# A change to a kernel

A Trainium2 kernel in raw Bass. Each change is traced through the code before it is run; then its result is given, and at the end why.

## The inputs

From the reference program:

~~~python
D_MODEL = 2048
BATCH = 1
SEQ = 256
DEPTH = 1
CHUNK = 64
MLSTM_HEADS = 8
MLSTM_WIDTH = D_MODEL
MLSTM_HEAD_DIM = MLSTM_WIDTH // MLSTM_HEADS
QK_CONV_WIDTH = 4
POOL_GROUPS = 4
POOL_WIDTH = D_MODEL // 2
POOL_GROUP_DIM = POOL_WIDTH // POOL_GROUPS
POOL_WINDOWS = (2, 4, 8, 16)
RMS_EPS = 1e-6
IN_SPLITS = (MLSTM_WIDTH, MLSTM_WIDTH, MLSTM_WIDTH, MLSTM_WIDTH, MLSTM_WIDTH,
             MLSTM_HEADS, MLSTM_HEADS, POOL_WIDTH, POOL_WIDTH, D_MODEL, D_MODEL)
IN_WIDTH = 5 * MLSTM_WIDTH + 2 * MLSTM_HEADS + 2 * POOL_WIDTH + 2 * D_MODEL
N_META = 16
D_MIX = D_MODEL
Q_BLOCK = 128
ROPE_THETA = 10000.0
A_HEADS = 8
A_QK_DIM = 64
A_V_DIM = 2 * A_QK_DIM
A_WIDTH = A_HEADS * A_V_DIM
B_HEADS = 8
B_Q_LORA = 512
B_KV_LORA = 256
B_NOPE = 128
B_ROPE = 64
B_V_DIM = 128
B_WIDTH = B_HEADS * B_V_DIM
A_Q_COLS = A_HEADS * 2 * A_QK_DIM
A_K_COLS = A_HEADS * 2 * A_QK_DIM
A_V_COLS = A_WIDTH
A_G_COLS = A_WIDTH
B_CQ_COLS = B_Q_LORA
B_CKV_COLS = B_KV_LORA
def setup_inputs(seed=0):
    out = dict(first_inputs(seed))
    for name, value in second_inputs(seed + 1).items():
        if name != "x":
            out[name + "_2"] = value
    return out
def setup_inputs(seed=0):
    import zlib
    import numpy as np
    out = dict(_drawn_inputs(seed))
    spreads = {}
    factors = {'mlstm_i_bias': 64.0,
     'qk_conv_b': 8.0,
     'mlstm_norm_w': 2.725,
     'attn_norm_w_2': 6.274,
     'diff_lambda_2': 2.871,
     'diff_subln_w_2': 32.357,
     'mla_q_norm_w_2': 8.0,
     'mla_kv_norm_w_2': 8.0,
     'final_norm_w_2': 8.195}
    for name, (base, spread) in spreads.items():
        noise = np.random.default_rng([zlib.crc32(name.encode()), seed]).standard_normal(out[name].shape)
        drawn = base * np.exp(spread * noise) if base else spread * noise
        out[name] = jnp.asarray(drawn.astype(out[name].dtype))
    for name, factor in factors.items():
        out[name] = (out[name] * factor).astype(out[name].dtype)
    return out
~~~

## The kernel

This version passes the check below. Parts that the changes do not touch are left out, as marked.

~~~python
import math
import numpy as np
import concourse.bass as bass
from concourse import mybir
F32 = mybir.dt.float32
F32R = mybir.dt.float32r
ACT = mybir.ActivationFunctionType
ALU = mybir.AluOpType
AX = mybir.AxisListType
P = 128
D = 2048
S = 256
META = 16
L2 = S + META
KC = D // P
TOK = S // P
H = 8
HD = D // H
VW = HD + 1
EPS = 1e-6
LAM0 = 0.8 - 0.6 * math.exp(-0.3 * 0)
MLA_SCALE = (128 + 64) ** -0.5
COLS = 512
SLOT_KC = 2
# ... lines 25 to 27 left out
GROUP = KC // SLOT_KC
# ... lines 29 to 45 left out
def slots_of(kind):
    return N_SLOTS.get(kind, GROUP)
def first_slots():
    at, out = 0, {}
    for name, kinds, times in STAGES:
        out[name] = at
        at += times * sum(map(slots_of, kinds))
    return out, at
FIRST, SLOTS = first_slots()
GATE_W = 32 + H
SLOT_W = 1088
RAMP = [4 * min(kc, 4) for kc in range(KC + 1)]
AHEAD, AT_HEAD = 64, 4
# ... lines 59 to 72 stand in the diff
        last = of
    return out
# ... lines 75 to 81 stand in the diff
    return n // RING if isinstance(n, int) else (n - r) // RING
def align(n):
# ... lines 84 to 90 left out
SMALL, SMALL_W = packed((
# ... lines 92 to 96 left out
CONST, CONST_W = packed((
    ("ones", 128), ("dmask", S), ("inv", 64), ("rel", KEYS),
    ("slope", 8), ("cos", L2), ("sin", L2), ("rot", 128)))
def build_program(nc, ctx, x, meta, w_stream, w_gates, pool_w, small_in, const_in, post_w, final_w, out):
    mrow_dram = nc.dram_tensor("bound_rows", (H, S), F32, kind="Internal").ap()
    x1_dram = nc.dram_tensor("x1_kept", (P, TOK, D), F32, kind="Internal").ap()
    BASE = 16512
    R_X, R_C, R_Y, R_Z, R_V, R_T = 51200, 86016, 118784, 152064, 168704, 185088
# ... lines 105 to 107 left out
    raw = [sb(f"raw{r}", [P, SLOT_KC, COLS], F32, r * KB4) for r in range(RING)]
    wh_at = [sb(f"wh{r}", [P, SLOT_W], F32R, RING * KB4 + r * 4 * SLOT_W) for r in range(RING)]
# ... lines 110 to 117 stand in the diff
        return lambda kc: t[:, kc * S + RAMP[kc]:(kc + 1) * S + RAMP[kc]]
    def headed(head, t):
# ... lines 120 to 122 left out
    def four(t, i):
        return t[:, bass.ds(i * 4, 4), :]
    def plain(t):
        return lambda kc: t[:, kc, :]
# ... lines 127 to 134 left out
    xn = sb("xn", [P, TOK, D], F32, R_Y)
# ... lines 136 to 166 left out
    stat = sb("stat", [P, 144], F32, T4)
    x2h = sb("x2h", [P, KC, L2], F32R, R_X)
    x2l = sb("x2l", [P, KC, L2], F32R, R_X + 17408)
# ... lines 170 to 173 left out
    ak = sb("ak", [P, H, L2], F32, R_C + 8192)
# ... lines 175 to 184 left out
    avt = sb("avt", [P, H, L2], F32, R_Z + 4608)
    gates = sb("gates", [P, KC, S], F32, R_Z)
# ... lines 187 to 205 left out
    ps = nc.alloc_psum_tensor("ps", [P, 8, 512], F32)
    def sm(name, a=0, n=None):
        lo, hi = SMALL[name]
        return small[:, lo + a:lo + a + (n or hi - lo - a)]
    def cn(name, a=0, n=None, p=P):
        lo, hi = CONST[name]
# ... lines 212 to 217 left out
    def r1_over(n, a=0):
        return r1row[:, a:L2].unsqueeze(1).to_broadcast([P, n, L2 - a])
# ... lines 220 to 225 left out
    def sem(name):
        if name not in sems:
            sems[name] = ctx.enter_context(nc.semaphore(name))
        return sems[name]
# ... lines 230 to 232 left out
    slots_done = sem("slots_done")
    s_tile = sem("first_tile_summed")
    psum_free = [sem("psum_free0"), sem("psum_free1")]
# ... lines 236 to 240 left out
        for name, kinds, times in STAGES:
# ... lines 242 to 245 left out
    def pe_group(pe, n, frees, out_at, moving, tiles, tokens, ring=0, kcs=KC, cols=COLS, before=None,
                 chunk=lambda kc: kc, first_tile_early=False, like=None, half=None):
        hi, lo = moving
# ... lines 249 to 251 left out
        for k, turn_of in steps:
# ... lines 253 to 257 left out
            layout = LAYOUTS[(n if like is None else like) + k]
            whr, wlr = slot_view(wh_at[r], layout), slot_view(wl_at[r], layout)
            def free(c, at):
                if k == 0 and c == 0:
                    for s, v, o in frees:
                        if o == at:
# ... lines 264 to 270 stand in the diff
                a, z = kc == 0, kc == kcs - 1
                kc = chunk(kc)
                if tiles:
                    for m in turn_of:
                        o, t = out_at(m), tiles[m]
                        free(c, m)
                        pe.matmul(o, hi(kc)[:, t], whr[:, c, 0:cols], start=a, stop=False)
                        pe.matmul(o, hi(kc)[:, t], wlr[:, c, 0:cols], start=False, stop=False)
                        last = pe.matmul(o, lo(kc)[:, t], whr[:, c, 0:cols], start=False, stop=z)
                else:
# ... lines 281 to 283 left out
                    pe.matmul(out_at(j), whr[:, c, f], hi(kc)[:, tokens], start=st, stop=False,
                              skip_group_check=True)
                    pe.matmul(out_at(j), whr[:, c, f], lo(kc)[:, tokens], start=False, stop=False,
# ... lines 287 to 293 stand in the diff
            elif k == kcs // SLOT_KC - 1:
                last.then_inc(s_tile, 1)
    def turned_chunk(c):
        bank = (4, 6, 2, 4)[c // 4] + c % 4 // 2
# ... lines 298 to 300 left out
    def whole_bank(first, width=COLS):
        return lambda m: ps[:, first + m, 0:width]
# ... lines 303 to 305 left out
        bank = TURNED_BANK[t]
        return ps[:, bank:bank + 2, :].rearrange("p b (j s) -> p (b j) s", j=2)
    s_x, s_small, s_const, s_wg = [sem(f"x_in{c}") for c in range(4)], sem("small_in"), sem("const_in"), sem("wg_in")
# ... lines 309 to 325 left out
    s_out_squares, s_post, s_x_again = sem("out_squares"), sem("post_w_in"), sem("x_again")
    s_out_mean, s_out_rstd, s_x1 = sem("out_mean"), sem("out_rstd"), sem("x1_done")
    s_out = sem("stored")
    s_meta, s_meta_squares, s_meta_mean, s_meta_rstd, s_meta_normed, s_meta_turned, s_meta_kept = (sem("meta_in"), sem("meta_squares"), sem("meta_mean"),
                                                      sem("meta_rstd"), sem("meta_normed"), sem("meta_turned"),
                                                      sem("meta_kept"))
# ... lines 332 to 337 stand in the diff
    s_cks, s_cksum, s_ckm, s_ckr, s_ckd, s_ckb, s_krm, s_ckl, s_kpe = (
        sem("ckv_squares"), sem("ckv_sums"), sem("ckv_mean"), sem("ckv_rstd"), sem("ckv_diagonal"),
# ... lines 340 to 344 left out
    s_gsum, s_gs, s_gate = sem("gate_summed"), sem("gate_sigmoid"), sem("gate_done")
# ... lines 346 to 357 left out
    @block.sync
    def _(sp):
# ... lines 360 to 366 stand in the diff
        sp.dma_start(wg[:, :, :], w_gates).then_inc(s_wg, 16)
        sp.dma_start(const[:, :], const_in).then_inc(s_const, 16)
        with sp.Fori(1, SLOTS // RING) as i:
            for r in range(RING):
                sp.wait_ge(split_done, i * RING + (r - RING + 1))
                sp.dma_start(raw[r][:, :, :], w_stream[bass.ds(i * RING + r, 1), :, :, :].rearrange(
# ... lines 373 to 383 left out
    def _(pe):
# ... lines 385 to 393 left out
        def warm(n):
            for _ in range(n):
                turn(ps[:, 0, 0:P], ident)
        pe.wait_ge(s_small, 16)
        def x_turn(q):
            pe.wait_ge(s_x[q], 2 * 16)
            for m in range(TOK):
# ... lines 401 to 409 stand in the diff
            off = 0
            in_loop = not isinstance(i, int)
            one = 1 if in_loop else i
            for j, kind in enumerate(kinds):
                by_token = kind in token_kinds
                pe_group(pe, FIRST[name] + i * per + off,
                         [(psum_free[j % 2], FIRST_G[name] // 2 + i * (len(kinds) // 2) + j // 2, 0)],
                         whole_bank(2 * (j % 2)) if by_token else half_bank(j % 2), moving[kind],
                         [slice(m * P, (m + 1) * P) for m in range(TOK)] if by_token else None, slice(0, S),
                         kcs=slots_of(kind) * SLOT_KC, like=FIRST[name] + one * per + off,
                         first_tile_early=name == "WO" and not in_loop and (i, j) == (1, 1), before=before and (lambda k, j=j, kind=kind: before(j, kind, k)))
                off += slots_of(kind)
# ... lines 422 to 430 stand in the diff
                pe.matmul(ps[:, 7, 0:S], cn("ones"), diag0[:, :], start=True, stop=True).then_inc(s_r0_spread, 1)
            if j == 0:
                pe.wait_ge(s_x_low, k + 1)
        groups("QK", 0, {"qk": X}, before=x_there)
# ... lines 435 to 526 left out
        def merged_there(i, j, k):
            pe.wait_ge(s_merged, (k * SLOT_KC + SLOT_KC - 1) // 4 + 1)
# ... lines 529 to 539 left out
        pe.wait_ge(psum_free[0], uses[0])
# ... lines 541 to 545 left out
        def x2_there(k):
            if k == 1:
                pe.wait_ge(psum_free[1], uses[1])
                pe.wait_ge(s_x2_low, 2)
# ... lines 550 to 555 left out
            pe.wait_ge(s_x2_low, k + 1)
# ... lines 557 to 655 left out
        def turn_gated(t):
# ... lines 657 to 661 left out
            if t == 2:
                pe.wait_ge(s_gsum, 4)
# ... lines 664 to 670 left out
        def quarter(p, k, odd):
            first = p if isinstance(p, int) else 2
# ... lines 673 to 722 left out
    def run(eng, split, evac, attend, attend_late, breaks):
        prev = None
        for at, (name, kinds, times) in enumerate(STAGES):
# ... lines 726 to 752 left out
            if times > 2:
                first, last = 1 + (name == "OZ"), times - (name == "G")
# ... lines 755 to 760 left out
            elif times == 2:
                body(1, prev)
            prev = (kinds[-1], times - 1, len(kinds) - 1)
    @block.scalar
    def _(act):
        def drain():
            act.drain()
        def split(n, r, layout):
            act.wait_ge(raw_in[r], 16 * slot_turn(n, r) + 16)
# ... lines 770 to 794 stand in the diff
                           accum_out=stat[:, 12 + 4 * m + q:13 + 4 * m + q])
            act.drain()
        def y_squares(q, m):
            act.wait_ge(s_y_summed, 2 * q + m + 1)
            act.activation(sqs[:, :], yn[:, m, q * COLS:(q + 1) * COLS], ACT.Square, scale=D ** -0.5,
                           accum_out=stat[:, 12 + 4 * m + q:13 + 4 * m + q])
            act.drain().then_inc(s_y_squares, 1)
        def evac(kind, k, i, j, done):
            if kind == "qk":
                q = i * 2 + j
                if k == 0:
                    act.wait_ge(psum_free[j], FIRST_G["QK"] // 2 + i + 1)
# ... lines 807 to 818 left out
            if kind == "v" and k == 0:
                act.wait_ge(slots_done, done)
# ... lines 821 to 826 left out
                last.then_inc(psum_free[j], 1)
            if kind == "o" and k == 0:
                act.wait_ge(psum_free[0], FIRST_G["OZ"] // 2 + i + 1)
                act.activation(work[0][:, :, :], work[0][:, :, :], ACT.Sigmoid)
            if kind == "z" and k == 0:
                act.wait_ge(psum_free[1], FIRST_G["OZ"] // 2 + i + 1)
                act.activation(work[1][:, :, :], work[2][:, :, :], ACT.Sigmoid).then_inc(s_z_sigmoid, 1)
            if kind == "zb" and k == 0:
                act.wait_ge(psum_free[1], FIRST_G["UZ"] // 2 + i + 1)
                act.activation(work[1][:, :, :], work[2][:, :, :], ACT.Sigmoid).then_inc(s_zb_sigmoid, 1)
            if kind == "ga" and k == 0:
                act.wait_ge(psum_free[0], FIRST_G["MG"] // 2 + i * 2 + 1)
                act.activation(work[0][:, :, :], work[0][:, :, :], ACT.Sigmoid).then_inc(s_ga, 1)
            if kind == "gb" and k == 0:
                act.wait_ge(psum_free[0], FIRST_G["MG"] // 2 + i * 2 + 2)
                act.activation(work[1][:, :, :], work[1][:, :, :], ACT.Sigmoid).then_inc(s_gb, 1)
            if kind == "wo" and k == 0:
                act.wait_ge(slots_done, done)
# ... lines 845 to 847 left out
                act.drain().then_inc(s_out_squares, 1)
            if kind == "ckv" and k == 0:
                act.wait_ge(slots_done, done)
                act.wait_ge(s_ckv_kept, 1)
                act.activation(sqk[:, :, :], ckvf[:, 0:2, :], ACT.Square).then_inc(s_cks, 1)
            if kind == "cq" and k == 0:
                act.wait_ge(slots_done, done)
# ... lines 855 to 857 left out
                act.drain().then_inc(psum_free[0], 1)
# ... lines 859 to 862 left out
            if kind == "uk" and k == 0:
                act.wait_ge(slots_done, done)
# ... lines 865 to 868 left out
            if kind == "uq" and k == 0:
                act.wait_ge(slots_done, done)
                act.activation(qn[:, 4 * j:4 * j + 4, :], banks(j), ACT.Copy).then_inc(psum_free[j], 1)
            if kind == "ur" and k == 0:
                act.wait_ge(slots_done, done)
                act.activation(work[1][:, :, :], banks(2), ACT.Copy)
                act.drain().then_inc(s_qpr, 1)
            if kind == "uv" and k == 0:
                act.wait_ge(slots_done, done)
# ... lines 878 to 883 left out
            if kind == "g" and k == (1 if isinstance(i, int) and i == 3 else 3):
                act.wait_ge(s_gsum, i + 1)
                wait(act, s_gate, i)
                act.activation(work[0][:, :, :], gates[:, bass.ds(i * 4, 4), :], ACT.Sigmoid).then_inc(s_gs, 1)
# ... lines 888 to 894 left out
        def quarter(p, k, odd, late):
            first = p if isinstance(p, int) else 2
# ... lines 897 to 931 left out
            if k == 3 and here and not late:
# ... lines 933 to 936 left out
                                   accum_out=stat[:, b + 18 + m:b + 19 + m])
                act.drain().then_inc(pair["squares"], 1)
# ... lines 939 to 947 stand in the diff
            if kind == "cq" and k == 3:
                x1_squares(2)
                x1_squares(3)
            if kind == "wo" and i == 0 and j == 0 and k == 4:
                act.wait_ge(s_meta, 16)
                act.wait_ge(s_merged, 4)
                act.activation(metasq[:, :], metan[:, :], ACT.Square, accum_out=stat[0:META, 24:25])
                act.drain().then_inc(s_meta_squares, 1)
            if kind == "ak" and j == 0 and k == 3:
# ... lines 957 to 1003 left out
        def x1_squares(c):
            m, q = c // 2, slice(c % 2 * 1024, c % 2 * 1024 + 1024)
            act.wait_ge(s_x1, 2 * c + 2)
            act.activation(work[0][:, :, :].rearrange("p a s -> p (a s)"), xr[:, m, q], ACT.Square,
                           scale=D ** -0.5, accum_out=stat[:, 44 + c:45 + c])
# ... lines 1009 to 1015 stand in the diff
            out_squares(3, 0)
            act.drain().then_inc(s_out_squares, 1)
            for t in range(LEAD):
                split(n + t, (n + t) % RING, LAYOUTS[n + t])
            act.wait_ge(slots_done, n)
            out_squares(3, 1)
            act.drain().then_inc(s_out_squares, 1)
# ... lines 1023 to 1047 left out
    def _(dve):
        tt, ts, stt = dve.tensor_tensor, dve.tensor_scalar, dve.scalar_tensor_tensor
        def drain():
            dve.drain()
        def split(n, r, layout):
            dve.wait_ge(wh_done, n + 1)
# ... lines 1054 to 1063 stand in the diff
        def x_mean():
            dve.wait_ge(s_x_squares, 4)
            for m in range(TOK):
                ts(stat[:, m:m + 1], stat[:, 4 + 2 * m:5 + 2 * m], stat[:, 5 + 2 * m:6 + 2 * m], EPS,
                   ALU.add, ALU.add).then_inc(s_x_mean, 1)
        def r0_diagonal():
            dve.wait_ge(s_rstd, TOK)
            for m in range(TOK):
                ts(diag0[:, m * P:(m + 1) * P], ident, stat[:, 2 + m:3 + m], None, ALU.mult)
# ... lines 1073 to 1082 stand in the diff
            drain()
            tt(lo, src, hi.bitcast(F32), ALU.subtract).then_inc(s, 1)
        def y_sum(q, m):
            c = slice(q * COLS, (q + 1) * COLS)
            tt(yn[:, m, c], ps[:, 2 * (1 - q % 2) + m, :], x1r[:, m, c], ALU.add).then_inc(s_y_summed, 1)
        def evac(kind, k, i, j, done):
            if kind == "qk":
                q = i * 2 + j
                if k == 0:
                    dve.wait_ge(slots_done, done)
# ... lines 1093 to 1096 left out
                    tt(work[1][:, :, :], banks(j), r0_over(4), ALU.mult).then_inc(psum_free[j], 1)
# ... lines 1098 to 1109 left out
                if k == 5:
                    dve.wait_ge(s_conv_sigmoid, q + 1)
                    tt(qk[:, bass.ds(q * 4, 4), :], work[0][:, :, :], work[1][:, :, :], ALU.mult).then_inc(s_qk, 1)
                    drain()
            if kind == "o" and k == 0:
                dve.wait_ge(slots_done, done)
                tt(work[0][:, :, :], banks(0), r0_over(4), ALU.mult).then_inc(psum_free[0], 1)
            if kind == "z":
                t = work[2]
                if k == 0:
                    dve.wait_ge(slots_done, done)
                    tt(t[:, :, :], banks(1), r0_over(4), ALU.mult).then_inc(psum_free[1], 1)
# ... lines 1122 to 1132 left out
            if kind == "u":
                u = upad
                if k == 0:
                    dve.wait_ge(slots_done, done)
                    dve.wait_ge(s_set, PAD_SET)
                    tt(upad[:, :, META:META + S], banks(0), r0_over(4), ALU.mult).then_inc(psum_free[0], 1)
# ... lines 1139 to 1149 left out
                if k == 3:
# ... lines 1151 to 1157 left out
                    tt(pooled[:, :, 0:16], work[0][:, :, 0:16], u[:, :, META:META + 16], ALU.subtract).then_inc(
                        s_pool, 1)
                    drain()
            if kind == "zb":
                t = work[2]
                if k == 0:
                    dve.wait_ge(slots_done, done)
                    tt(t[:, :, :], banks(1), r0_over(4), ALU.mult).then_inc(psum_free[1], 1)
# ... lines 1166 to 1178 left out
            if kind in ("ga", "gb") and k == 0:
                dve.wait_ge(slots_done, done)
                tt(work[kind == "gb"][:, :, :], banks(0), r0_over(4), ALU.mult).then_inc(psum_free[0], 1)
            if kind == "pa" and k == 0:
                dve.wait_ge(slots_done, done)
                dve.wait_ge(s_ga, i + 1)
                tt(work[2][:, :, :], banks(1), work[0][:, :, :], ALU.mult).then_inc(psum_free[1], 1)
            if kind == "pb":
                if k == 0:
                    dve.wait_ge(slots_done, done)
                    dve.wait_ge(s_gb, i + 1)
                    tt(work[3][:, :, :], banks(1), work[1][:, :, :], ALU.mult).then_inc(psum_free[1], 1)
# ... lines 1191 to 1197 left out
            if kind == "wo" and k == 1:
                q = i * 2 + j
                dve.wait_ge(s_out_squares, q + 1)
                dve.wait_ge(s_post, 16)
                c = slice(q * COLS, (q + 1) * COLS)
                tt(on[:, :, c], ps[:, 2 * j:2 * j + 2, :],
                   postw[:, c].unsqueeze(1).to_broadcast([P, TOK, COLS]), ALU.mult).then_inc(psum_free[j], 1)
            if kind == "cq":
                if k == 3:
                    dve.wait_ge(s_cqs, 1)
                    ts(stat[:, 36:38], stat[:, 36:38], 1.0 / COLS, EPS, ALU.mult, ALU.add).then_inc(s_cqm, 1)
                if k == 5:
                    dve.wait_ge(s_cqr, 1)
                    for m in range(TOK):
                        ts(cqn[:, m, :], cqn[:, m, :], stat[:, 38 + m:39 + m], None, ALU.mult)
                    dve.drain().then_inc(s_cqn, 1)
            if kind == "ckv" and k == 0:
                dve.wait_ge(slots_done, done)
# ... lines 1216 to 1239 stand in the diff
                dve.wait_ge(slots_done, done)
                dve.wait_ge(s_x1_back, 16)
                for m in range(TOK):
                    y_sum(i * 2 + j, m)
            if kind == "w2" and k == 3:
                q = i * 2 + j
                dve.wait_ge(s_y_squares, 2 * q + 2)
                dve.wait_ge(s_final_w_in, 16)
# ... lines 1248 to 1253 stand in the diff
            tt(g, g, work[0][:, :, :], ALU.mult).then_inc(s_gate, 1)
            drain()
        def out_gated(turn):
            c = slice(4 * OUT_ORDER[turn], 4 * OUT_ORDER[turn] + 4)
            dve.wait_ge(pair["normed_m" if turn % 2 else "normed_d"], 4 * (turn // 2) + 4)
            tt(gates[:, c, :], gates[:, c, :], oall[:, c, :], ALU.mult).then_inc(s_out_gated, 1)
# ... lines 1260 to 1267 left out
        def quarter(p, k, odd, late):
            first = p if isinstance(p, int) else 2
# ... lines 1270 to 1272 left out
            if k == 0 and not late:
# ... lines 1274 to 1277 left out
                if here:
# ... lines 1279 to 1286 left out
                    ts(stat[:, b + 4:b + 8], stat[:, b:b + 4], -0.125, None, ALU.mult).then_inc(pair["max_d"], 1)
# ... lines 1288 to 1300 left out
            if k == 1 and late:
                if here:
# ... lines 1303 to 1306 left out
                    for t, (lo, w) in enumerate(segs):
                        dve.tensor_reduce(stat[:, b + 26 + t:b + 27 + t], pm[odd][:, lo:lo + w], AX.X, ALU.max)
                    drain()
                    ts(stat[:, b + 28:b + 30], stat[:, b + 26:b + 28], -MLA_SCALE, None, ALU.mult).then_inc(
                        pair["max_m"], 1)
            if k == 3 and here and not late:
                dve.wait_ge(pair["exp_m"], p + 1)
                dve.reciprocal(stat[:, b + 32:b + 34], stat[:, b + 30:b + 32]).then_inc(pair["inverse_m"], 1)
                dve.wait_ge(pair["squares"], p + 1)
                ts(stat[:, b + 20:b + 22], stat[:, b + 18:b + 20], 1.0 / P, EPS, ALU.mult, ALU.add).then_inc(
# ... lines 1317 to 1328 stand in the diff
                dve.wait_ge(s_x1_squares, 4)
                for m in range(TOK):
                    ts(stat[:, 26 + m:27 + m], stat[:, 44 + 2 * m:45 + 2 * m], stat[:, 45 + 2 * m:46 + 2 * m], EPS,
                       ALU.add, ALU.add)
                dve.drain().then_inc(s_x1_mean, 1)
            if kind == "cq" and k == 6:
# ... lines 1335 to 1343 left out
            if kind == "wo" and j == 0:
                if i == 0 and k == 6:
                    dve.wait_ge(s_meta_squares, 1)
                    ts(stat[0:META, 24:25], stat[0:META, 24:25], 1.0 / D, EPS, ALU.mult, ALU.add).then_inc(s_meta_mean, 1)
                if i == 1 and k == 0:
                    dve.wait_ge(s_meta_rstd, 1)
                    ts(metan[:, :], metan[:, :], stat[0:META, 25:26], None, ALU.mult).then_inc(s_meta_normed, 1)
# ... lines 1351 to 1358 left out
            if kind == "ak" and j == 0 and k == 1:
# ... lines 1360 to 1363 left out
                dve.tensor_reduce(stat[:, 40:42], lt, AX.X, ALU.add).then_inc(s_l1, 1)
# ... lines 1365 to 1369 left out
            if kind == "ak" and j == 0 and k == 3:
                dve.wait_ge(s_cksum, 1)
                ts(stat[:, 30:33], ps[:, 5, 0:3], 1.0 / S, EPS, ALU.mult, ALU.add).then_inc(s_ckm, 1)
# ... lines 1373 to 1392 left out
            if kind == "av" and j == 0 and k == 5:
# ... lines 1394 to 1398 left out
                tt(kpe[:, :], kpe[:, :], f, ALU.add).then_inc(s_kpe, 1)
# ... lines 1400 to 1415 left out
            if kind == "uk" and j == 1 and k == 0:
                dve.wait_ge(s_qpm, 1)
                wide = [P, 4, S]
                tt(work[2][:, :, :], ps[:, 4:6, :].rearrange("p b (j s) -> p (b j) s", j=2),
                   cn("sin", META, S).unsqueeze(1).to_broadcast(wide), ALU.mult).then_inc(s_rotation_used, 1)
                tt(qp[:, :, :], work[1][:, :, :], cn("cos", META, S).unsqueeze(1).to_broadcast(wide), ALU.mult)
                drain()
                tt(qp[:, :, :], qp[:, :, :], work[2][:, :, :], ALU.add).then_inc(s_qp, 1)
            if kind == "g":
                quarter(i * 2 + k // 4, k % 4, k // 4, False)
            if kind == "w2" and i == 0 and j == 0 and k < 2:
# ... lines 1427 to 1432 stand in the diff
                tt(wgl[:, :, :], wg[:, :, :], wgh[:, :, :].bitcast(F32), ALU.subtract).then_inc(s_wgl, 1)
            if kind == "v" and i == 0 and j == 0 and k == 2:
# ... lines 1435 to 1483 left out
        def head_divided(h, k):
# ... lines 1485 to 1493 left out
            if k == 5:
                dve.wait_ge(s_head_squares, h + 1)
                ts(stat[:, 6:8], stat[:, 4:6], 1.0 / HD, EPS, ALU.mult, ALU.add).then_inc(s_head_mean, 1)
            if k == 6:
# ... lines 1498 to 1500 left out
                for m in range(TOK):
                    ts(hn[:, m, :], ps[:, 6 + m, 0:HD], stat[:, 10 + m:11 + m], None, ALU.mult)
                dve.drain().then_inc(s_head_normed, 1)
        def gated_heads(i, k, first):
            t = work[2]
            if k == first:
                dve.wait_ge(s_head_kept, i * 2 + 3)
                tt(t[:, :, :], t[:, :, :], work[3][:, :, :], ALU.mult)
                drain()
# ... lines 1510 to 1526 stand in the diff
                else:
                    drain()
            def x1_rows(m, pieces):
                dve.wait_ge(s_out_rstd, m + 1)
                for q in pieces:
                    c = slice(q * COLS, (q + 1) * COLS)
                    stt(out=xr[:, m, c], in0=on[:, m, c], scalar=stat[:, 22 + m:23 + m], in1=xr[:, m, c],
# ... lines 1534 to 1546 stand in the diff
        def attend_late(kind, k, i, j):
            if kind == "g":
                quarter(i * 2 + k // 4, k % 4, k // 4, True)
            if kind == "w2" and i == 0 and j == 0 and k < 2:
                quarter(H, k, 0, True)
            if kind == "g" and isinstance(i, int) and i == 3 or kind == "w2" and i == 0 and j == 0:
# ... lines 1553 to 1568 left out
        for m in range(TOK):
            if m == 0:
                dve.wait_ge(s_tile, 2)
            else:
                dve.wait_ge(slots_done, SLOTS)
# ... lines 1574 to 1577 left out
            ts(stat[:, 20 + m:21 + m], stat[:, 15 + 4 * m:16 + 4 * m], stat[:, 26 + m:27 + m], None,
               ALU.add).then_inc(s_y_mean, 1)
# ... lines 1580 to 1585 left out
    def _(pool):
        pool.memset(vn[:, :, :].rearrange("p m (h d) -> p m h d", h=H)[:, :, :, HD:VW], 1.0).then_inc(s_set, 1)
        half = sm("half", 0, 2)
        pool.wait_ge(s_small_rest, 16)
        for m in range(TOK):
            pool.wait_ge(s_x_mean, m + 1)
            pool.tensor_tensor(stat[:, 2 + m:3 + m], stat[:, m:m + 1], half[:, 0:1], ALU.pow).then_inc(s_rstd, 1)
        def set_down(h):
            pool.tensor_copy(kst[:, :, :], qk[:, bass.ds(h * 2 + KC, 2), :]).then_inc(s_head_keys, 1)
            wait(pool, s_head_exponent, h)
            pool.dma_start(mrow[:, :], mrow_dram[bass.ds(h, 1), :].to_broadcast([P, S])).then_inc(s_bound_in, 16)
        def rstd(h):
            pool.wait_ge(s_head_mean, h + 1)
            pool.tensor_tensor(stat[:, 8:10], stat[:, 6:8], half, ALU.pow).then_inc(s_head_rstd, 1)
# ... lines 1600 to 1618 left out
        pool.memset(upad[:, :, 0:META], 0.0).then_inc(s_set, 1)
# ... lines 1620 to 1623 left out
        pool.wait_ge(slots_done, FIRST["WO"])
# ... lines 1625 to 1629 left out
        pool.tensor_tensor(stat[0:META, 25:26], stat[0:META, 24:25], sm("half", 0, 1)[0:META, :], ALU.pow).then_inc(s_meta_rstd, 1)
        for m in range(TOK):
            pool.wait_ge(s_out_mean, m + 1)
            pool.tensor_tensor(stat[:, 22 + m:23 + m], stat[:, 20 + m:21 + m], half[:, 0:1], ALU.pow).then_inc(s_out_rstd, 1)
# ... lines 1634 to 1636 left out
        pool.tensor_tensor(stat[:, 28:30], stat[:, 26:28], half, ALU.pow).then_inc(s_x1_rstd, 1)
# ... lines 1638 to 1644 left out
        pool.tensor_tensor(stat[:, 38:40], stat[:, 36:38], half, ALU.pow).then_inc(s_cqr, 1)
        pool.wait_ge(s_ckm, 1)
        pool.tensor_tensor(stat[:, 33:36], stat[:, 30:33], const3, ALU.pow).then_inc(s_ckr, 1)
        def set_queries(p):
            pool.tensor_copy(qst[1][:, :], qn[:, bass.ds(p, 1), :].rearrange("p o s -> p (o s)")).then_inc(
                pair["queries"], 1)
            pool.drain()
            for b in range(2):
                r = slice(64 * b, 64 * b + 64)
                pool.tensor_copy(qhalf[b][r, :], aq[r, bass.ds(p, 1), :].rearrange("p o s -> p (o s)")).then_inc(
                    pair["queries"], 1)
            pool.drain()
        def set_rotated(t, odd):
            r = slice(64 * odd, 64 * odd + 64)
            pool.tensor_copy(qrot[odd][r, :], qp[r, bass.ds(t, 1), :].rearrange("p o s -> p (o s)")).then_inc(
                pair["queries"], 1)
            pool.drain()
        def pair_rstd(p, odd):
            b = 64 + 40 * odd
            pool.wait_ge(pair["mean"], p + 1)
            pool.tensor_tensor(stat[:, b + 22:b + 24], stat[:, b + 20:b + 22], half, ALU.pow).then_inc(pair["rstd"], 1)
# ... lines 1666 to 1693 left out
        for m in range(TOK):
            pool.wait_ge(s_y_mean, m + 1)
            pool.tensor_tensor(stat[:, 22 + m:23 + m], stat[:, 20 + m:21 + m], half[:, 0:1], ALU.pow).then_inc(s_y_rstd, 1)
def small_array(v):
    a = np.zeros((P, SMALL_W), np.float32)
    def put(name, m):
        lo, hi = SMALL[name]
# ... lines 1701 to 1721 left out
def const_array():
    a = np.zeros((P, CONST_W), np.float32)
    def put(name, m):
        lo, hi = CONST[name]
# ... lines 1726 to 1738 left out
    half = 32
# ... lines 1740 to 1750 left out
def stream_array(v):
# ... lines 1752 to 1754 left out
    w_in, w2 = v["w_in"].reshape(D, -1), v["w_in_2"].reshape(D, -1)
    cuts = np.cumsum([0, D, D, D, D, D, H, H, D // 2, D // 2, D, D])
    q, k, vv, o, z, _, _, u, zb, ga, gb = (groups(w_in[:, a:b]) if b - a >= COLS else None
                                           for a, b in zip(cuts, cuts[1:]))
    pa, pb = groups(v["w_proj_mlstm"].reshape(D, D)), groups(v["w_proj_pool"].reshape(D // 2, D))
    wo = groups(v["w_out"].reshape(D, D))
    aq, ak, av, ag = (groups(w2[:, i * 1024:(i + 1) * 1024]) for i in range(4))
    cq, bg = groups(w2[:, 4096:4608]), groups(w2[:, 4928:5952])
    kr = w2[:, 4864:4928]
    ckv = groups(np.concatenate([w2[:, 4608:4864], kr, kr, np.zeros((D, 128), w2.dtype)], 1))
# ... lines 1765 to 1767 left out
    uk, uv = groups(ukv[:, :, 0].reshape(256, 1024)), groups(ukv[:, :, 1].reshape(256, 1024))
# ... lines 1769 to 1803 left out
~~~

## The check

Each version is built for the chip and then run in the instruction-level simulator with its race detector on. The run must end, and the outputs must be finite and agree with the reference within bounds. A version can fail by a data race, a semaphore race, a deadlock, NaN or inf, wrong values, a read of memory that it has not written, or a refusal by the build. The simulator fills memory that was never written with NaN and refuses most reads of bytes that still belong to an earlier tile.

## Change 1, to the kernel above

~~~diff
--- before.py
+++ after.py
@@ -59,14 +59,12 @@
 BY_FEATURE, BY_TOKEN, SECOND, SECOND_KEYS = (48, 512), (0, 512), (0, 528), (16, 528)
 ON_RAMP, TOKEN_RAMP = (0, 512), (16, 512)
 LAYOUT_OF = {"qk": ON_RAMP, "o": ON_RAMP, "z": ON_RAMP, "u": ON_RAMP, "zb": ON_RAMP, "ga": ON_RAMP, "gb": ON_RAMP, "pa": ON_RAMP, "pb": ON_RAMP,
-             "v": TOKEN_RAMP, "wo": BY_TOKEN, "uv": BY_TOKEN, "w2": BY_TOKEN, "ckv": SECOND_KEYS,
+             "v": TOKEN_RAMP, "wo": BY_TOKEN, "cq": BY_TOKEN, "g": BY_TOKEN, "uv": BY_TOKEN, "w2": BY_TOKEN, "ckv": SECOND_KEYS,
              "ak": SECOND_KEYS, "av": SECOND_KEYS, "aq": SECOND}
-EQUAL_PLACES = ((16, 528), (48, 528))
 def slot_layouts():
     out, last = [], []
     for name, kinds, times in STAGES:
-        of = [EQUAL_PLACES[k % 2] if kind in ("cq", "g") else LAYOUT_OF.get(kind, BY_FEATURE)
-              for kind in kinds for k in range(slots_of(kind))] * times
+        of = [LAYOUT_OF.get(kind, BY_FEATURE) for kind in kinds for _ in range(slots_of(kind))] * times
         if name in ("V", "WO"):
             of[:LEAD] = last[:LEAD]
         out += of
@@ -75,7 +73,7 @@
 LAYOUTS = slot_layouts()
 OUT_ORDER = (0, 2, 1, 3)
 UK_BANKS, UV_BANK = ((0, 1, 2, 3), (6, 7, 0, 1)), (2, 5)
-GATED_AT = (("g", 0), ("g", 5), ("w2", 1), ("w2", 1))
+GATED_AT = (("g", 0), ("g", 5), ("w2", 0), ("w2", 1))
 TURNED_AT = (("g", 6), ("w2", 0), ("w2", 2), ("w2", 4))
 TURNED_BANK = (2, 4, 0, 4)
 def slot_turn(n, r):
@@ -110,8 +108,7 @@
     wl_at = [sb(f"wl{r}", [P, SLOT_W], F32R, RING * KB4 + (RING + r) * 4 * SLOT_W) for r in range(RING)]
     def slot_view(slot, layout):
         first, pitch = layout
-        base = min(first, SLOT_W - SLOT_KC * pitch)
-        return slot[:, base:base + SLOT_KC * pitch].rearrange("p (c n) -> p c n", n=pitch)[:, :, first - base:first - base + COLS]
+        return slot[:, first:first + SLOT_KC * pitch].rearrange("p (c n) -> p c n", n=pitch)[:, :, 0:COLS]
     xh = sb("xh", [P, KC * S + RAMP[KC]], F32R, R_X)
     xl = sb("xl", [P, KC * S + RAMP[KC]], F32R, R_X + 16640)
     def ramped(t):
@@ -264,7 +261,7 @@
                             wait(pe, s, v)
             two = tokens and tokens.stop - tokens.start <= S
             js = range(1 if tiles else cols // P)
-            by_columns = half and k == kcs // SLOT_KC - 1
+            by_columns = half and k in (0, kcs // SLOT_KC - 1)
             for c, j in [(c, j) for j in js for c in range(SLOT_KC)] if by_columns else [
                     (c, j) for c in range(SLOT_KC) for j in js]:
                 kc = k * SLOT_KC + c
@@ -287,7 +284,7 @@
                               skip_group_check=True)
                     last = pe.matmul(out_at(j), wlr[:, c, f], hi(kc)[:, tokens], start=False, stop=z,
                                      skip_group_check=True)
-                    if by_columns and (c, j) == (SLOT_KC - 1, 1):
+                    if by_columns and k > 0 and (c, j) == (SLOT_KC - 1, 1):
                         last.then_inc(half, 1)
             if not tiles or turn_of[-1] == len(tiles) - 1:
                 last.then_inc(slots_done, 1)
@@ -332,6 +329,7 @@
     s_xkept, s_x1_squares, s_x1_mean, s_x1_rstd, s_x2_turned, s_x2_high, s_x2_low = (
         sem("x1_kept"), sem("x1_squares"), sem("x1_mean"), sem("x1_rstd"), sem("x2_turned"),
         sem("x2_high"), sem("x2_low"))
+    s_x2_high_first = sem("x2_high_first")
     s_uk_kept, s_uv_kept, s_rotation_used = sem("uk_kept"), sem("uv_kept"), sem("rotation_used")
     s_keys_half = sem("keys_half")
     s_r1_diagonal, s_r1_spread, s_ckv_kept = sem("r1_diagonal"), sem("r1_spread"), sem("ckv_kept")
@@ -360,7 +358,7 @@
         sp.dma_start(small[:, 0:SMALL_FIRST], small_in[:, 0:SMALL_FIRST]).then_inc(s_small, 16)
         for n in range(RING):
             q = slice(n * COLS, (n + 1) * COLS)
-            for m in range(TOK):
+            for m in range(TOK if n else 1):
                 sp.dma_start(xn[:, m, q], x[m * P:(m + 1) * P, q]).then_inc(s_x[n], 16)
             sp.dma_start(raw[n][:, :, :], w_stream[n]).then_inc(raw_in[n], 16)
         sp.dma_start(small[:, SMALL_FIRST:], small_in[:, SMALL_FIRST:]).then_inc(s_small_rest, 16)
@@ -401,9 +399,9 @@
                 for c in range(4 * q, 4 * q + 4):
                     last = turn(turned_chunk(c)[:, m * P:(m + 1) * P], xn[:, m, c * P:(c + 1) * P])
             last.then_inc(s_x_turned, 1)
-        warm(12)
+        warm(18)
         x_turn(0)
-        x_turn(1)
+        warm(16)
         def groups(name, i, moving, token_kinds=(), before=None):
             kinds = dict((a, b) for a, b, _ in STAGES)[name]
             per = sum(map(slots_of, kinds))
@@ -422,9 +420,9 @@
         X, Y, Z = (ramped(xh), ramped(xl)), (plain(yh), plain(yl)), (plain(zh), plain(zl))
         XQ, XM = (headed(xqh, xh), headed(xql, xl)), (headed(xmh, xh), headed(xml, xl))
         def x_there(j, kind, k):
-            if j == 0 and k in (1, 2):
+            if j == 0 and k in (1, 2, 3):
                 pe.wait_ge(s_x_low, 2)
-                x_turn(k + 1)
+                x_turn(k)
             if j == 1 and k == 0:
                 pe.wait_ge(s_r0_diagonal, 1)
                 pe.wait_ge(s_const, 16)
@@ -770,25 +768,27 @@
             wait(act, slots_done, n - RING + 1)
             act.activation(slot_view(wh_at[r], layout), raw[r][:, :, :], ACT.Copy).then_inc(wh_done, 1)
         act.sem_inc(s_head_kept, 1)
+        act.dma_start(xn[:, 1, 0:COLS], x[P:2 * P, 0:COLS]).then_inc(s_x[0], 16)
         def x_squares(m, h):
             q = slice(h * 1024, h * 1024 + 1024)
             act.wait_ge(s_x[2 * h + 1], 2 * 16)
             act.activation(xsq[:, m, q], xn[:, m, q], ACT.Square, scale=D ** -0.5,
                            accum_out=stat[:, 4 + 2 * m + h:5 + 2 * m + h])
             act.drain().then_inc(s_x_squares, 1)
-        def high_parts(hi, b, name, s):
+        def high_parts(hi, b, name, s, first=None):
             for p in range(2 * b, 2 * b + 2):
                 for c in (2 * p, 2 * p + 1):
                     last = act.activation(hi(c), turned_chunk(c), ACT.Copy,
                                           scale=sm(name, c, 1))
+                    if first and c == 0:
+                        last.then_inc(first, 1)
                 last.then_inc(s, 1)
         def x_high_parts(b):
             act.wait_ge(s_x_turned, b + 1)
             high_parts(ramped(xh), b, "norm_pre", s_x_high)
+        split(0, 0, LAYOUTS[0])
         x_high_parts(0)
-        split(0, 0, LAYOUTS[0])
         split(1, 1, LAYOUTS[1])
-        x_high_parts(1)
         split(2, 2, LAYOUTS[2])
         def out_squares(q, m):
             act.activation(work[1][:, 0:2, :].rearrange("p a s -> p (a s)"), ps[:, 2 * (q % 2) + m, :], ACT.Square,
@@ -939,9 +939,9 @@
                 keep(pair["kept_m"], pair["turned_m"])
         def attend(kind, k, i, j):
             if kind == "qk" and isinstance(i, int) and j == 0:
-                if k in (1, 2):
-                    x_high_parts(k + 1)
-                for n in ((0,), (1,), (), (2,), (3,), (), (), ())[k]:
+                if k in (1, 2, 3):
+                    x_high_parts(k)
+                for n in ((0,), (), (1,), (2,), (3,), (), (), ())[k]:
                     x_squares(n % 2, n // 2)
             if kind == "cq" and k in (1, 2):
                 x2_high_parts(k + 1)
@@ -1009,7 +1009,7 @@
             act.drain().then_inc(s_x1_squares, 1)
         def x2_high_parts(b):
             act.wait_ge(s_x2_turned, b + 1)
-            high_parts(plain(x2h[:, :, META:L2]), b, "attn_norm", s_x2_high)
+            high_parts(plain(x2h[:, :, META:L2]), b, "attn_norm", s_x2_high, s_x2_high_first)
         def between():
             n = FIRST["CKQ"]
             act.wait_ge(s_tile, 1)
@@ -1054,10 +1054,13 @@
             tt(slot_view(wl_at[r], layout), raw[r][:, :, :], slot_view(wh_at[r], layout).bitcast(F32),
                ALU.subtract).then_inc(split_done, 1)
         dve.sem_inc(s_y, 1)
-        def low_parts(lo, hi, b, name, s_high, s):
+        def low_parts(lo, hi, b, name, s_high, s, first=None):
             for p in range(2 * b, 2 * b + 2):
-                dve.wait_ge(s_high, p + 1)
                 for c in (2 * p, 2 * p + 1):
+                    if first and c == 0:
+                        dve.wait_ge(first, 1)
+                    else:
+                        dve.wait_ge(s_high, p + 1)
                     last = stt(out=lo(c), in0=turned_chunk(c), scalar=sm(name, c, 1),
                                in1=hi(c).bitcast(F32), op0=ALU.mult, op1=ALU.subtract)
                 last.then_inc(s, 1)
@@ -1073,10 +1076,9 @@
             dve.drain().then_inc(s_r0_diagonal, 1)
         def x_low_parts(b):
             low_parts(ramped(xl), ramped(xh), b, "norm_pre", s_x_high, s_x_low)
+        split(0, 0, LAYOUTS[0])
         x_low_parts(0)
-        split(0, 0, LAYOUTS[0])
         split(1, 1, LAYOUTS[1])
-        x_low_parts(1)
         split(2, 2, LAYOUTS[2])
         def split_high_low(hi, lo, src, s):
             dve.tensor_copy(hi, src)
@@ -1216,24 +1218,15 @@
                 tt(ckvf[:, :, :], ps[:, 2:5, 0:L2], r1_over(3), ALU.mult).then_inc(psum_free[1], 1)
                 dve.drain().then_inc(s_ckv_kept, 1)
             if kind in ("ak", "av") and k == 0:
-                dve.wait_ge(s_keys_half, (2 if kind == "av" else 0) + j + 1)
-                to = ak if kind == "ak" else avt
-                for b in range(2):
-                    if b == 1:
-                        dve.wait_ge(slots_done, done)
-                    tt(to[:, 4 * j + 2 * b:4 * j + 2 * b + 2, :], ps[:, 2 * b:2 * b + 2, 0:L2], r1_over(2),
-                       ALU.mult).then_inc(psum_free[b], 1)
+                dve.wait_ge(slots_done, done)
+                keys_half(kind, j, 1)
                 if kind == "av":
                     dve.drain().then_inc(s_avt, 1)
             if kind == "aq" and k == 0:
                 dve.wait_ge(slots_done, done)
                 tt(aq[:, 4 * j:4 * j + 4, :], banks(j), r1_over(4, META), ALU.mult).then_inc(psum_free[j], 1)
-            if kind == "g" and k == 0:
-                dve.wait_ge(slots_done, done)
-                for m in range(TOK):
-                    last = ts(gates[:, bass.ds(i * 4, 4), m * P:(m + 1) * P],
-                              ps[:, m, :].rearrange("p (c d) -> p c d", d=P), stat[:, 28 + m:29 + m], None, ALU.mult)
-                last.then_inc(s_gsum, 1)
+            if kind == "g" and k == 0 and not (isinstance(i, int) and i == 3):
+                gates_scaled(i)
             if kind == "g" and k == 4 and not (isinstance(i, int) and i == 3):
                 gate(i)
             if kind == "w2" and k == 0:
@@ -1248,6 +1241,16 @@
                 c = slice(q * COLS, (q + 1) * COLS)
                 tt(yn[:, :, c], yn[:, :, c], finalw[:, c].unsqueeze(1).to_broadcast([P, TOK, COLS]),
                    ALU.mult).then_inc(s_y_weighted, 1)
+        def keys_half(kind, j, b):
+            to = ak if kind == "ak" else avt
+            tt(to[:, 4 * j + 2 * b:4 * j + 2 * b + 2, :], ps[:, 2 * b:2 * b + 2, 0:L2], r1_over(2),
+               ALU.mult).then_inc(psum_free[b], 1)
+        def gates_scaled(i):
+            dve.wait_ge(slots_done, FIRST["G"] + (i + 1) * GROUP)
+            for m in range(TOK):
+                last = ts(gates[:, bass.ds(i * 4, 4), m * P:(m + 1) * P],
+                          ps[:, m, :].rearrange("p (c d) -> p c d", d=P), stat[:, 28 + m:29 + m], None, ALU.mult)
+            last.then_inc(s_gsum, 1)
         def gate(i):
             dve.wait_ge(s_gs, i + 1)
             g = gates[:, bass.ds(i * 4, 4), :]
@@ -1317,12 +1320,15 @@
                     pair["mean"], 1)
         def attend(kind, k, i, j):
             if kind == "qk" and isinstance(i, int) and j == 0:
-                if k in (1, 2):
-                    x_low_parts(k + 1)
+                if k in (1, 2, 3):
+                    x_low_parts(k)
                 if k == 4:
                     x_mean()
                 if k == 5:
                     r0_diagonal()
+            if kind in ("ak", "av") and k == GROUP - 1:
+                dve.wait_ge(s_keys_half, (2 if kind == "av" else 0) + j + 1)
+                keys_half(kind, j, 0)
             if kind == "cq" and k in (1, 2):
                 x2_low_parts(k + 1)
             if kind == "cq" and k == 4:
@@ -1427,6 +1433,7 @@
                 quarter(H, k, 0, False)
             if kind == "g" and isinstance(i, int) and i == 3 or kind == "w2" and i == 0 and j == 0:
                 if (kind, k) == GATED_AT[2]:
+                    gates_scaled(3)
                     out_gated(2)
             if kind == "qk" and isinstance(i, int) and j == 0 and k == 7:
                 dve.wait_ge(s_wgh, 1)
@@ -1510,17 +1517,14 @@
             if k == first + 2:
                 split_high_low(four(yh, i), four(yl, i), t[:, :, :], s_y)
                 drain()
-        def row_mean(m, s):
-            dve.tensor_reduce(stat[:, 20 + m:21 + m], stat[:, 12 + 4 * m:16 + 4 * m], AX.X, ALU.add)
-            drain()
-            ts(stat[:, 20 + m:21 + m], stat[:, 20 + m:21 + m], 1.0 / D, EPS, ALU.mult, ALU.add).then_inc(s, 1)
         def x2_low_parts(b):
-            low_parts(plain(x2l[:, :, META:L2]), plain(x2h[:, :, META:L2]), b, "attn_norm", s_x2_high, s_x2_low)
+            low_parts(plain(x2l[:, :, META:L2]), plain(x2h[:, :, META:L2]), b, "attn_norm", s_x2_high, s_x2_low, s_x2_high_first)
         def between():
             c3 = slice(3 * COLS, D)
             def mean(m):
                 dve.wait_ge(s_out_squares, 4 + m)
-                row_mean(m, s_out_mean)
+                ts(stat[:, 20 + m:21 + m], stat[:, 15 + 4 * m:16 + 4 * m], 1.0 / D, stat[:, 34 + m:35 + m], ALU.mult,
+                   ALU.add).then_inc(s_out_mean, 1)
                 tt(on[:, m, c3], ps[:, 2 + m, :], postw[:, c3], ALU.mult)
                 if m == 1:
                     dve.drain().then_inc(psum_free[1], 1)
@@ -1534,13 +1538,19 @@
                         op0=ALU.mult, op1=ALU.add).then_inc(s_x1, 1)
             n = FIRST["CKQ"]
             dve.wait_ge(s_x_again, 16)
+            dve.wait_ge(s_out_squares, 3)
+            for m in range(TOK):
+                dve.tensor_reduce(stat[:, 34 + m:35 + m], stat[:, 12 + 4 * m:15 + 4 * m], AX.X, ALU.add)
+            drain()
+            ts(stat[:, 34:36], stat[:, 34:36], 1.0 / D, EPS, ALU.mult, ALU.add)
+            drain()
             mean(0)
             x1_rows(0, range(4))
             split(n, n % RING, LAYOUTS[n])
             mean(1)
-            x1_rows(1, range(3))
+            x1_rows(1, range(2))
             x2_low_parts(0)
-            x1_rows(1, [3])
+            x1_rows(1, range(2, 4))
             for t in range(1, LEAD):
                 split(n + t, (n + t) % RING, LAYOUTS[n + t])
             x2_low_parts(1)
~~~

### Trace

1. The hunks in order.
- Layouts: `cq` and `g` become BY_TOKEN (0,512); EQUAL_PLACES goes; GATED_AT[2] moves from ("w2",1) to ("w2",0).
- `slot_view`: the `base` clamp goes.
- `pe_group`: column order also at k=0; the `half` increment only for k>0.
- New semaphore `s_x2_high_first`.
- `xn[:,1,0:COLS]` is loaded from the ACT queue.
- PE start: `warm(18)`, `x_turn(0)`, `warm(16)`; `x_turn(1..3)` at QK k=1,2,3. ACT and DVE high and low parts follow; split 0 comes first.
- `high_parts`/`low_parts` take `first`, used for x2 only.
- `ak`/`av` evacuation is split: banks 0-1 at k=7, banks 2-3 at the old place.
- `gates_scaled`: trip 3 moves into `attend`.
- `between`: partial means go in stat 34:36; the x1 row order changes.

2. Does any view leave the slot? SLOT_W is 1088. (48,512) ends at 48+1024=1072, (0,528) at 1056, (16,528) at 1072, (16,512) at 1040, (0,512) at 1024. All fit, so the clamp was not needed by any remaining layout. Writer and reader both take LAYOUTS, built from one table, so the change of `cq` and `g` reaches both.

3. The x load. `s_x[0]` gets 16 from SP and 16 from ACT, and `pe.wait_ge(s_x[q], 2 * 16)` needs both in full. No partial total meets 32. `x_squares(0,0)` reads columns 0-1023 but waits only on `s_x[1]`. Could it read columns 0-511 too early? ACT has already passed `x_high_parts(0)`, which waits `s_x_turned` 1, posted by PE after `s_x[0]`=32. For h=1, at k=3 and k=4, `x_high_parts(2)` at k=2 gives the same order for columns 1024-1535. This closes.

4. QK's first group. Slot 0 needs `s_x_low`≥1 and slot 1 needs 2, both from `x_low_parts(0)`. At k=1 PE waits for 2 and turns block 1 into banks 6-7. ACT `x_high_parts(1)` at k=1 waits for turn count 2, then DVE raises `s_x_low` to 4, which covers slots 2 and 3. At k=2 block 2 goes to banks 2-3, giving 6. At k=3 block 3 goes to banks 4-5, giving 8 for slots 6 and 7. The reuse of banks 4-5 by block 3 follows `s_x_low`≥2, so ACT and DVE have finished block 0 there. Splits 0 to 2 come before the loop on both engines, and split 0 waits only for its load. No cycle appears. `x_mean` at k=4 waits for four squares, which ACT makes at k=0, 2, 3 and 4.

5. Key groups. At k=0 the order becomes j outer, c inner, so each j still meets c=0, the chunk with `a` true, first. The lines setting `st` are left out. `half` fires only at k=7, for (c,j)=(1,1), after columns 0 and 1 are complete. DVE's `keys_half(kind, j, 0)` waits 1, 2 for `ak` and 3, 4 for `av`, then reads banks 0-1 while PE writes banks 2-3. The second half waits `slots_done`. `r1_over` was already read by the `ckv` evacuation, so its row is written. `psum_free[0]` and `[1]` still rise once per group. What else occupies `ak`'s bytes one step earlier stands in left-out lines.

6. Gates. Trips 0 to 2 keep their place with `FIRST["G"] + (i + 1) * GROUP`, equal to the slots through that trip. Trip 3 is done at w2 k=0, before `out_gated(2)`. ACT's sigmoid of trip 3 waits `s_gsum` 4, and so does PE at `t == 2`; both have the increment. `out_gated(2)` waits `normed_d` 8 one step earlier than before. Could its producer need a later DVE step? `quarter(H, 0, ...)` stands ahead of it; the lines that raise `normed_d` are left out, so no deadlock can be shown.

7. Mean of `between`. `s_out_squares`≥3 covers q=0,1,2 of the norm squares. The reduce takes stat 12+4m to 14+4m and writes 34 and 35; a drain, an in-place scale plus EPS, and a drain follow. Then `ts` computes square3/D + stat[34+m], algebraically the old value. An immediate with a [P,1] operand is legal. Later `stat[:, 33:36]` is overwritten by Pool only for `ckr`, after these reads.

8. Row order. `x1_rows(1, range(2))` now runs before `x2_low_parts(0)`, previously three pieces. Block 0 of the turn needs piece 0 only; `s_x1` is then 6. Block 1 covers piece 1. PE's waits there are left out, but block 0, the first that DVE waits for, needs no later piece.

9. The early start of x2's low parts. ACT's chunk loop: `last = act.activation(hi(c), turned_chunk(c), ACT.Copy, ...)`, then at c=0 `last.then_inc(first, 1)`, then chunk 1, then `s_x2_high`. DVE at c=0 has only `dve.wait_ge(first, 1)` and reads `turned_chunk(0)`; `s_high` is waited for at c=1. Is chunk 0's `hi` written? Yes, the increment is on its writer. Which banks? `bank = (4, 6, 2, 4)[c // 4] + c % 4 // 2`: c=0 gives 4, c=1 gives 4. So ACT may be reading chunk 1 from bank 4 while DVE reads chunk 0 from bank 4, all 128 partitions on both sides.

10. Does anything order the pair? DVE's read of chunk 0 follows ACT's chunk 0, not ACT's chunk 1; ACT's chunk 1 waits for nothing of DVE. Before the change `dve.wait_ge(s_high, p + 1)` came first, and p is exactly one bank, so ACT had left it. The Trainium skill's PSUM page says that a ScalarE read with a VectorE read of one bank and quadrant collides, disjoint columns included, and can return wrong data. The columns differ and neither side writes, so a byte-level detector would see nothing; only a bank-level check that counts reads does.

11. Weighing. The rest of the change closes where its lines are printed. The one pair left without order is ACT's chunk 1 against DVE's chunk 0 in bank 4, in the x2 block 0 step. The overlap is likely, since DVE is released exactly when ACT turns to chunk 1. The forecast is a PSUM bank conflict between those two reads, with real doubt whether read against read is counted; if not, the version should pass.

Verdict before the run: it fails with a data race (chance of passing: 48 in 100).

### Result

The version failed with a data race.

~~~text
PsumBankConflict: PSUM bank conflict (core 0): DVE READ(ps) and the earlier Activation READ(ps) both use PSUM bank 4, partitions 0-31, and nothing orders them: the earlier instruction is Activation instruction #475 and engine DVE is only synchronized with Activation instructions through #474.
Prior Instruction I-10118 : ACT Activation out=[dt.float32r@x2h_104_set+288:[[4352, 128], [1, 256]]] in=[dt.float32@ps_set+2304:[[4096, 128], [1, 256]], 0, dt.float32@small_97_set+329:[[613, 128], [1, 1]], 0] func=ActivationFunctionType.Copy  update:S[x2_high]++1
Current Instruction I-12326 : DVE TensorScalarPtr wait:S[x2_high_first]>=1 out=[dt.float32r@x2l_105_set+16:[[4352, 128], [1, 256]]] in=[dt.float32@ps_set+2048:[[4096, 128], [1, 256]], dt.float32@small_97_set+328:[[613, 128], [1, 1]], dt.float32@x2h_104_set+16:[[4352, 128], [1, 256]]] op0=AluOpType.mult reverse0=False op1=AluOpType.subtract reverse1=False apply_transpose=False is_tensor_scalar_addr=False is_scalar_tensor_tensor=True is_tensor_tensor_scan=False negate_second_output=False 
~~~

## Trying a fix

Steps 9 and 10 found this: Activation #475 is chunk 1's `x2_high` read, and DVE, released by `s_x2_high_first`, knows only #474. The pair shares bank 4, so only `s_x2_high` can release DVE; delaying ACT would merely serialise them. No other printed call passes `first`.

~~~diff
--- before.py
+++ after.py
@@ -330,5 +330,4 @@
         sem("x1_kept"), sem("x1_squares"), sem("x1_mean"), sem("x1_rstd"), sem("x2_turned"),
         sem("x2_high"), sem("x2_low"))
-    s_x2_high_first = sem("x2_high_first")
     s_uk_kept, s_uv_kept, s_rotation_used = sem("uk_kept"), sem("uv_kept"), sem("rotation_used")
     s_keys_half = sem("keys_half")
@@ -1010,5 +1009,5 @@
         def x2_high_parts(b):
             act.wait_ge(s_x2_turned, b + 1)
-            high_parts(plain(x2h[:, :, META:L2]), b, "attn_norm", s_x2_high, s_x2_high_first)
+            high_parts(plain(x2h[:, :, META:L2]), b, "attn_norm", s_x2_high)
         def between():
             n = FIRST["CKQ"]
@@ -1519,5 +1518,5 @@
                 drain()
         def x2_low_parts(b):
-            low_parts(plain(x2l[:, :, META:L2]), plain(x2h[:, :, META:L2]), b, "attn_norm", s_x2_high, s_x2_low, s_x2_high_first)
+            low_parts(plain(x2l[:, :, META:L2]), plain(x2h[:, :, META:L2]), b, "attn_norm", s_x2_high, s_x2_low)
         def between():
             c3 = slice(3 * COLS, D)
~~~

With `first` left at None, DVE waits for `s_x2_high` at p + 1 before either chunk of a bank, so ACT has finished both reads there. `s_x2_high` and `s_x2_low` keep their counts, and no waiter of the removed semaphore remains. The risk is a fault later in the program that this stop hid: the earlier `keys_half` write at k=7, or `out_gated(2)` at w2 k=0, both resting partly on left-out lines. Passing is the likelier outcome. Chance of passing: 79 in 100.

The patched version passed the check.

The run confirms that making DVE wait for ACT's last read of the bank closes the conflict and that no later fault shows in the simulator; the patched version was not run on a chip. The patch cures the fault and gives up the early start on chunk 0. The cause's "only `s_x2_high` can release DVE" is too strong: any increment on ACT's chunk 1 copy would do, and a wait before that copy for DVE's read of chunk 0 would order the pair too. The `first` branches in `high_parts` and `low_parts` are now dead and could go.

## Why change 1 failed

The deciding rule stands on the Trainium skill's PSUM page and in the message: two engines in one bank and quadrant need an order, even for reads of disjoint columns. Before the change, `dve.wait_ge(s_high, p + 1)` protected these lines, because p covers exactly one bank. A run on a chip would go wrong if the reads overlapped: for a ScalarE read against a VectorE read the page reports error 1004, and that colliding readers mostly get wrong data.

The trace in hindsight. The forecast before the first run was right, and steps 9 and 10 decided it. The result settles the doubt in steps 10 and 11 whether reads against reads count: the message names two READs. It does not show the "likely" overlap of step 11, since the checker objects to the missing order alone. Step 4's "split 0 waits only for its load" is not true of DVE, whose split 0 waits for `wh_done`; nothing in the result turns on it. The patched version keeps the early key halves, the moved gates, the new means and the row order, so the doubts left open in steps 5, 6 and 8, which rested on left-out lines, brought no failure in the simulator. No run tested those hunks alone.

To carry over. When a semaphore is moved to release a reader after a smaller piece, check whether the engine that posts it goes on, with no other order, in the same PSUM bank and quadrant. Any two of TensorE, ScalarE and VectorE in one bank and quadrant need an order, reads of different columns included.
